# A change to a kernel

A Trainium2 kernel in Tile. Each change is traced through the code before it is run; then its result is given, and at the end why.

## The inputs

From the reference program:

~~~python
D_MODEL = 1024
BATCH = 1
SEQ = 512
DEPTH = 2
CHUNK = 64
PE_DIM = 256
EPS = 1e-6
M_HEADS = 4
M_DK = 256
M_DV = 256
M_QK = M_HEADS * M_DK
M_V = M_HEADS * M_DV
CONV_K = 4
R_HEADS = 4
R_DK = 256
R_DV = 512
R_QK = R_HEADS * R_DK
R_V = R_HEADS * R_DV
ROPE_BASE = 10000.0
D_FF = 4 * D_MODEL
IN_SIZES = (M_QK, M_QK, M_V, M_V, M_HEADS, M_HEADS, R_QK, R_QK, R_V, R_V, D_MODEL, D_MODEL)
N_IN = M_QK * 2 + M_V * 2 + M_HEADS * 2 + R_QK * 2 + R_V * 2 + D_MODEL * 2
F_GATE_OFFSET = M_QK * 2 + M_V * 2 + M_HEADS
kernel_name = "hybrid_mlstm_retention_griffin_block"
_drawn_inputs = setup_inputs
def setup_inputs(seed: int = 0) -> dict:
    key = jax.random.key(seed)
    ks = jax.random.split(key, 24)
    f32 = jnp.float32
    def nrm(k, shape, scale):
        return jax.random.normal(k, shape, f32) * scale
    def gain(k, shape):
        return 1.0 + 0.05 * jax.random.normal(k, shape, f32)
    b_in = nrm(ks[4], (DEPTH, N_IN), 0.02)
    f_bias = jnp.linspace(3.0, 6.0, M_HEADS, dtype=f32)[None, :] + nrm(ks[5], (DEPTH, M_HEADS), 0.1)
    b_in = b_in.at[:, F_GATE_OFFSET:F_GATE_OFFSET + M_HEADS].set(f_bias)
    return {
        "x": nrm(ks[0], (BATCH, SEQ, D_MODEL), 1.0),
        "p": nrm(ks[1], (DEPTH, BATCH, SEQ, PE_DIM), 1.0),
        "norm1_g": gain(ks[2], (DEPTH, D_MODEL)),
        "w_in": nrm(ks[3], (DEPTH, D_MODEL, N_IN), D_MODEL ** -0.5),
        "b_in": b_in,
        "conv_w": nrm(ks[6], (DEPTH, CONV_K, 2 * M_QK), CONV_K ** -0.5),
        "conv_b": nrm(ks[7], (DEPTH, 2 * M_QK), 0.02),
        "m_norm_g": gain(ks[8], (DEPTH, M_V)),
        "r_norm_g": gain(ks[9], (DEPTH, R_V)),
        "w_bm": nrm(ks[10], (DEPTH, M_V, D_MODEL), M_V ** -0.5),
        "w_br": nrm(ks[11], (DEPTH, R_V, D_MODEL), R_V ** -0.5),
        "w_out": nrm(ks[12], (DEPTH, D_MODEL, D_MODEL), D_MODEL ** -0.5),
        "norm2_g": gain(ks[13], (DEPTH, D_MODEL)),
        "w_ff1": nrm(ks[14], (DEPTH, D_MODEL, D_FF), D_MODEL ** -0.5),
        "b_ff1": nrm(ks[15], (DEPTH, D_FF), 0.02),
        "w_ff2": nrm(ks[16], (DEPTH, D_FF, D_MODEL), D_FF ** -0.5),
        "b_ff2": nrm(ks[17], (DEPTH, D_MODEL), 0.02),
        "norm3_g": gain(ks[18], (DEPTH, D_MODEL)),
        "w_pe_gate": nrm(ks[19], (DEPTH, D_MODEL, D_MODEL), D_MODEL ** -0.5),
        "w_pe": nrm(ks[20], (DEPTH, PE_DIM, D_MODEL), PE_DIM ** -0.5),
        "final_g": gain(ks[21], (D_MODEL,)),
    }
def setup_inputs(seed=0):
    import zlib
    import numpy as np
    out = dict(_drawn_inputs(seed))
    spreads = {}
    factors = {'conv_b': 8.0, 'm_norm_g': 3.27, 'r_norm_g': 2.972, 'b_ff2': 3.229, 'norm3_g': 7.145}
    for name, (base, spread) in spreads.items():
        noise = np.random.default_rng([zlib.crc32(name.encode()), seed]).standard_normal(out[name].shape)
        drawn = base * np.exp(spread * noise) if base else spread * noise
        out[name] = __import__('jax').numpy.asarray(drawn.astype(out[name].dtype))
    for name, factor in factors.items():
        out[name] = (out[name] * factor).astype(out[name].dtype)
    return out
~~~

## The kernel

This version passes the check below. Parts that the changes do not touch are left out, as marked.

~~~python
from contextlib import ExitStack
import numpy as np
import concourse.bass as bass
import concourse.tile as tile
from concourse import mybir
F32 = mybir.dt.float32
F32R = mybir.dt.float32r
AF = mybir.ActivationFunctionType
OP = mybir.AluOpType
SYNC = mybir.DependencyInfo(mybir.DependencyClass.Sync, mybir.DependencyReason.DATA)
ORDER = mybir.DependencyInfo(mybir.DependencyClass.NoSync, mybir.DependencyReason.DATA)
P = 128
T = 512
NT = T // P
D = 1024
KT = D // P
L = 2
H = 4
EPS = 1e-6
Q = 512
S = 256
UN = 1024
LOOK = 2
WARM = 20
NTMP = 6
RAWS = 4
PIECES = 3
PAD = 48
LAST = 4
SIGN = (1.0, -1.0)
CQ, CK, CV, CO, CI, CF = 0, 1024, 2048, 3072, 4096, 4100
CRQ, CRK, CRV, CRG, CGM, CGR = 4104, 5128, 6152, 8200, 10248, 11272
_B = {}
# ... lines 34 to 39 left out
NB = _nb
def ff_order():
    seq = [("f", 0, p) for p in range(4)]
    for b in range(3):
        seq.append(("f", b + 1, 0))
        seq += [("o", b, p) for p in range(4)]
        seq += [("f", b + 1, p) for p in range(1, 4)]
    return seq, [("o", 3, p) for p in range(4)]
PRODUCTS = {"P1": ("A", 0, 0), "P5": ("A", 1, 4), "P2": ("B", 0, 2), "P6": ("B", 1, 5), "P3": ("C", 0, 6),
            "P7": ("C", 1, 3), "P4": ("D", 0, 1)}
PIECE = {"A": ("B11", "t1"), "C": ("B22", "t3"), "B": ("B21",), "D": ()}
GIVEN = ("B11", "B12", "B21", "B22")
MADE = {"t1": ("B12", "B11"), "t3": ("B12", "B22"), "t2": ("t1", "B22"), "t4": ("t2", "B21")}
WIDE = {"P1": ("B11", 0), "P5": ("t1", 4), "P6": ("t2", 5), "P2": ("B21", 2), "P7": ("t3", 3), "P3": ("B22", 6),
        "P4": ("t4", 1)}
TURNS = [(x, u) for x in ("P1", "P5") for u in range(2)] + [(x, u) for u in range(2) for x in ("P6", "P2")]
TURNS += [(x, u) for x in ("P7", "P3", "P4") for u in range(2)]
HALVES = [(WIDE[x][0], u) for x, u in TURNS]
STEP, SHARE = 4.5, 0.7
TIME = {"PAIR": (9.9, 3.9), "WIDE": (5.45, 2.7)}
def parts_of(u):
    return {"PAIR": list(PIECE), "WIDE": HALVES}.get(u[0], [0])
READY = {"P1": 2, "P4": 2, "P5": 3, "P2": 4, "P6": 4, "P3": 4, "P7": 5}
def is_wide(g):
    return g[1][:2] == "rv"
def MADE_OF(g):
    return ("t1", "t3", "t2") if is_wide(g) else ("t1", "t3")
# ... lines 67 to 69 left out
        def rqk(h):
            return [("w_in", 0, c + k * 256) for k in (h, h + 1) for c in (CRQ, CRK)]
        def rg(h):
            return [("w_in", 0, CRG + h * 512 + 256 * p) for p in range(4)]
# ... lines 74 to 84 left out
def unit_list(i):
    u = [("IF",)]
    def t8(w, col, row=0):
        u.append(("T8", w, row, col))
    def v(col):
        for k in range(4):
            u.append(("V", k, col))
    def pair(g, p):
        u.append(("PAIR", (i, g), p))
    def mqk(h):
        for d in range(2):
            t8("w_in", CQ + h * 256 + d * P)
        for d in range(2):
            t8("w_in", CK + h * 256 + d * P)
    def mo(h):
        for d in range(2):
            t8("w_in", CO + h * 256 + d * P)
    def rqk(h):
        for a in range(2):
            pair(f"rqk{h // 2 * 2}", h % 2 * 2 + a)
    def rg(h):
        for a in range(2):
            pair(f"rg{h // 2 * 2}", h % 2 * 2 + a)
    def full(w, col=0, row=0, lo=0, hi=8):
        for c in range(lo, hi):
            t8(w, col + c * P, row)
# ... lines 111 to 122 left out
    mo(3)
    u.append(("WIDE", (i, "rv0"), 0))
    full("w_bm", 0, 0, 0, 4)
    rqk(0)
# ... lines 127 to 130 left out
    rg(0)
    u.append(("WIDE", (i, "rv2"), 0))
    rqk(2)
    rg(1)
# ... lines 135 to 141 left out
    full("w_out")
    def pairs(seq):
        for kind, b, p in seq:
            if kind == "f":
                t8("w_ff1", b * 1024 + 256 * p)
                t8("w_ff1", b * 1024 + 256 * p + P)
            else:
                pair(f"ff{b}", p)
    pairs(ff_order()[0])
    u.append(("PE", 0))
    u.append(("PE", 1))
    pairs(ff_order()[1])
    full("w_pe_gate")
    return u
def build(ctx, tc, ins, out):
    nc = tc.nc
    ve, ac, gp, te = nc.vector, nc.scalar, nc.gpsimd, nc.tensor
    units = [u for i in range(L) for u in unit_list(i)]
    NU = len(units)
    def pool(name, bufs, **kw):
        return ctx.enter_context(tc.tile_pool(name=name, bufs=bufs, **kw))
    def phase(name, side, bufs=1):
        return tc.alloc_tile_pool(name=name, bufs=bufs, side=side, reuse_waits="tile")
# ... lines 165 to 167 left out
    padp.tile([P, PAD], F32, name="pad")
    wpool = pool("w", PIECES)
    bpool = pool("big", 1)
    opool = pool("one", 1)
    psum = pool("ps", 8, space=bass.MemoryType.PSUM)
    cur = {}
    def shift(pl, side, start):
        if (side == "left") == start:
            pl.tile([P, 16 if start else 48], F32, name="shift", tag="shift")
# ... lines 177 to 179 left out
    bm_dram = tc.dram_tile([L, KT, P, T], F32, name="bm_spill")
    rv_dram = tc.dram_tile([L, 2, NT, P, T], F32, name="rv_spill")
    bc = cpool.tile([P, L, NB], F32, name="bc")
    nc.scalar.dma_start(bc[:, 0, :], ins["vecs"][0])
    ident = cpool.tile([P, P], F32, name="ident")
    ones_r = cpool.tile([P, P], F32R, name="ones_r")
    ones = ones_r.bitcast(F32)
    gp.memset(ones, 1.0)
    nhalf = cpool.tile([P, NT], F32, name="nhalf")
    gp.memset(nhalf, -0.5)
    def ps(name):
        return psum.tile([P, T], F32, name=name, tag="ps")
    def tmp(name, dt=F32):
        return cur["tmp"].tile([P, T], dt, name=name, tag="t", bufs=cur["ntmp"])
    def split(src, hi_ap, lo_ap):
        a = ac.activation(hi_ap, src, AF.Copy)
        return a, ve.tensor_sub(lo_ap, src, hi_ap.bitcast(F32))
    def in_order(kind, *new):
        for a, b in zip(cur.get(kind, ()), new):
            tc.add_manual_dep(b.ins, a.ins.name, ORDER, reason="order of the weights")
        cur[kind] = new
    index, given, sums = {}, {}, {}
    at = {"unit": 0, "credit": -12.0, "prep": 0, "load": 0, "whole": 0, "step": 0, "wpairs": 0, "wwide": 0}
    for g, v in groups().items():
        index[g] = len(index)
# ... lines 205 to 211 left out
    def block(g, x):
        return given[g, x] if x in GIVEN else sums[g, x]
    def flat(a):
        return a.rearrange("a p q -> (a p q)").rearrange("(r w) -> r w", r=P)
    def sum_steps():
        out = []
        for g in index:
            out += [(g, "t1", 0), (g, "t3", 0), (g, "t1", 1), (g, "t3", 1)]
            if is_wide(g):
                out += [(g, "t2", 0), (g, "t2", 1)]
        return out
    steps = sum_steps()
    made = {g: 0 for g in index}
    def step():
        g, x, a = steps[at["step"]]
        at["step"] += 1
        made[g] += 1
        kw = {"accum_op": OP.add} if a else {}
        dma = gp.dma_start(flat(block(g, x)), flat(block(g, MADE[x][a])), max_dma_last_dim=4096, **kw)
        tc.add_manual_dep(dma.ins, cur["mm"].ins.name, SYNC, reason="pace of the sums")
    def tick(kind=None):
        t, load = TIME.get(kind, (5.45, 1.5))
        at["credit"] += SHARE * t - load
        while at["step"] < len(steps) and at["credit"] >= 0:
            at["credit"] -= STEP * len(groups()[steps[at["step"]][0]]) / 4 if not is_wide(steps[at["step"]][0]) else STEP
            step()
    def next_unit():
        n = at["unit"]
        at["unit"] += 1
        tick(units[n][0])
        return n
    order = [(n, x) for n, u in enumerate(units) for x in parts_of(u)]
    place = {x: k for k, x in enumerate(order)}
    loads = [(n, x) for n, x in order if x != "D" and x not in (("t4", 0), ("t4", 1))]
    raws, pieces, kept = {}, {}, {}
    formed = {}
    room = unit_list(0).index(("T8", "w_out", 0, 0))
    cur["room"], cur["more"] = (), None
    def fill_raws(most=RAWS + 1):
        while at["load"] < len(loads) and len(raws) + len(kept) < most:
            n, x = loads[at["load"]]
            r = None
            if n in cur["room"] and cur["more"] not in raws:
                cur["more"] = n, x
                r = cur["low"].tile([P, UN], F32, name=f"wr{at['load']}", tag="wrx", bufs=1)
            elif len(raws) - (cur["more"] in raws) >= RAWS:
                break
            raws[n, x] = r = r or wpool.tile([P, UN], F32, name=f"wr{at['load']}", tag="wr", bufs=RAWS)
            if x:
                _, g, p = units[n]
                assert made[g] == 2 * len(MADE_OF(g)), (g, made[g], at["unit"])
                if is_wide(g):
                    in_order("load", nc.sync.dma_start(r, block(g, x[0])[x[1]]))
                else:
                    for k, y in enumerate(PIECE[x]):
                        in_order("load", nc.sync.dma_start(r[:, k * Q:(k + 1) * Q], block(g, y)[p]))
            else:
                in_order("load", nc.sync.dma_start(r, ins["wstream"][at["whole"]]))
                at["whole"] += 1
            at["load"] += 1
    def prep_next():
        n, x = order[at["prep"]]
        at["prep"] += 1
        fill_raws()
        w = Q if x == "D" else UN
        pl = cur["last"] if n >= NU - LAST else wpool
        kw = {"tag": "d", "bufs": 2} if x == "D" else {"tag": "l", "bufs": 2 * LAST} if pl is not wpool else {
            "tag": "w", "bufs": 2 * PIECES}
        wide = isinstance(x, tuple)
        nm = f"{x[0]}{x[1]}" if wide else x
        out_ = [pl.tile([P, w], F32R, name=f"w{a}{n}_{nm}", **kw) for a in "hl"]
        r = formed.pop((n, x), None)
        if r is None:
            r = raws.pop((n, x))
        in_order("prep", *split(r[:, :w], *out_))
        pieces[n, x] = out_
        if x == "A" or wide and x[0] == "t2":
            kept[n, x] = r
        elif x == "C":
            ve.tensor_tensor(raws[n, "B"][:, Q:], kept.pop((n, "A"))[:, Q:], r[:, :Q], OP.add)
# ... lines 292 to 294 left out
        elif wide and x[0] == "B21":
            t = cur["br"].tile([P, UN], F32, name=f"t4{n}_{x[1]}", tag=("ph", "pl")[x[1]])
            ve.tensor_tensor(t, kept.pop((n, ("t2", x[1]))), r, OP.add)
            formed[n, ("t4", x[1])] = t
    def ready(k):
        while at["prep"] < min(len(order), k + 1):
            prep_next()
    def unit(kind):
        n = next_unit()
        assert units[n][0] == kind, (units[n], kind)
        ready(place[n, 0] + LOOK)
        return units[n], *pieces.pop((n, 0))
    def mm3(o, sh, sl, mh, ml, first, last):
        te.matmul(o, sh, mh, start=first, stop=False)
        te.matmul(o, sh, ml, start=False, stop=False)
        cur["mm"] = te.matmul(o, sl, mh, start=False, stop=last)
    def t8(act, name):
        _, wh, wl = unit("T8")
        o = ps(name)
        for k in range(KT):
            s = slice(k * P, (k + 1) * P)
            mm3(o, wh[:, s], wl[:, s], act[0][k], act[1][k], k == 0, k == KT - 1)
            if k == 3:
                flush()
        return o
    def acts(pl, name):
        hi, lo = [], []
        for k in range(KT):
            hi.append(pl.tile([P, T], F32R, name=f"{name}h{k}", tag="ah", bufs=KT))
            lo.append(pl.tile([P, T], F32R, name=f"{name}l{k}", tag="al", bufs=KT))
        return hi, lo
    later = []
    def flush():
        while later:
            later.pop()()
    def run_pair(name, act, done):
# ... lines 331 to 333 left out
        def product(x):
# ... lines 335 to 349 left out
            done(x, o)
        def last():
            product("P4")
            for w in PIECE:
                del pieces[n, w]
# ... lines 355 to 360 left out
    def run_wide(name, act, done, mid=None):
        n = next_unit()
        assert units[n][0] == "WIDE", units[n]
        bank = {}
        for x, u in TURNS:
            y, j = WIDE[x]
            if u and x != "P6":
                tick("WIDE")
            if (x, u) == ("P6", 0):
                flush()
            if (x, u) == ("P7", 0) and mid:
                mid()
            b = {"P2": "b", "P5": "c", "P3": "c"}.get(x, "a")
            first = x in ("P1", "P2", "P5")
            if first and u == 0:
                bank[b] = [ps(f"{name}{b}{t}") for t in range(2)]
            ready(place[n, (y, u)] + LOOK)
            wh, wl = pieces.pop((n, (y, u)))
            for k in (2 * u, 2 * u + 1):
                h, l = act[k](j)
                s = slice(k % 2 * T, (k % 2 + 1) * T)
                f, e = first and k == 0, k == 3
                for t in range(2):
                    ts = slice(t * P, (t + 1) * P)
                    o = bank[b][t]
                    te.matmul(o, h[:, ts], wh[:, s], start=f, stop=False, skip_group_check=True)
                    te.matmul(o, h[:, ts], wl[:, s], start=False, stop=False, skip_group_check=True)
                    cur["mm"] = te.matmul(o, l[:, ts], wh[:, s], start=False, stop=e, skip_group_check=True)
            if u:
                for t in range(2):
                    done(x, t, bank[b][t])
    def pair_tiles(name, act, consume, y=None):
# ... lines 393 to 410 left out
        run_pair(name, act, done)
    def pair_operand(name, st, hi, lo):
        v = st.rearrange("p (q t) -> p q t", t=S)
        ve.tensor_tensor(v[:, 4:6, :], v[:, 1:3, :], v[:, 0:1, :].to_broadcast([P, 2, S]), OP.subtract)
        ve.scalar_tensor_tensor(v[:, 6, :], v[:, 5, :], -1.0, v[:, 1, :], OP.mult, OP.subtract)
        ve.scalar_tensor_tensor(v[:, 7, :], v[:, 6, :], -1.0, v[:, 3, :], OP.mult, OP.subtract)
        split(st[:, 4 * S:8 * S], hi[:, 3 * S:7 * S], lo[:, 3 * S:7 * S])
    def pair_quarters(st, hi, lo):
        split(st[:, S:4 * S], hi[:, 0:3 * S], lo[:, 0:3 * S])
    def operand_sums(name, t, hi, lo, u=None):
        u = u or [tmp(f"{name}u{a}") for a in range(2)]
        a, b = slice(0, S), slice(S, T)
        ve.tensor_tensor(u[0][:, a], t[0][:, b], t[0][:, a], OP.subtract)
        ve.tensor_tensor(u[0][:, b], t[1][:, a], t[0][:, a], OP.subtract)
        ve.scalar_tensor_tensor(u[1][:, a], u[0][:, b], -1.0, t[0][:, b], OP.mult, OP.subtract)
        ve.scalar_tensor_tensor(u[1][:, b], u[1][:, a], -1.0, t[1][:, b], OP.mult, OP.subtract)
        for a in range(2):
            split(u[a], hi[a], lo[a])
    def sevenfold(act, sums):
        def parts(k):
            def get(j):
                if j < 3:
                    a, c = ((2 * k, 1), (2 * k + 1, 0), (2 * k + 1, 1))[j]
                    return [t[a][:, c * S:(c + 1) * S] for t in act]
                a, c = 2 * k + (j - 3) // 2, (j - 3) % 2
                return [t[a][:, c * S:(c + 1) * S] for t in sums]
            return get
        return [parts(k) for k in range(4)]
    class Norm:
        def __init__(self, name, i, gain, act=None, j0=0, j1=NT):
            self.name, self.i, self.gain = name, i, gain
            self.n = j1 - j0
            self.s = slice(j0 * P, j1 * P)
            self.half = "2" if j0 else ""
            self.act = act
            self.sum = None
        def col(self, k):
            o, _ = _B[self.gain]
            return bc[:, self.i, o + k:o + k + 1]
        def tile(self, k, x):
            self.operand(k, x)
            self.square(k, x)
        def operand(self, k, x):
            hi, lo = self.act[0][k], self.act[1][k]
            ac.activation(hi, x, AF.Copy, scale=self.col(k))
            ve.scalar_tensor_tensor(lo, x, self.col(k), hi.bitcast(F32), OP.mult, OP.subtract)
        def square(self, k, x, pool=False):
            w = self.n * P
            x = x[:, self.s]
            if self.sum is None:
                pl = cur["last"] if self.half else opool
                sq = pl.tile([P, w if self.half else T], F32, name=f"{self.name}sum", tag="ssum", bufs=1)[:, :w]
            else:
                sq = tmp(f"{self.name}sq{k}")[:, :w]
            if pool:
                gp.tensor_tensor(sq, x, x, OP.mult)
            else:
                ac.activation(sq, x, AF.Square)
            if self.sum is None:
                self.sum = sq
            elif k == KT - 1 and self.n < NT:
                self.tail = sq
            elif k == KT - 1:
                ve.tensor_tensor(self.sum, self.sum, sq, OP.add)
            else:
                gp.tensor_tensor(self.sum, self.sum, sq, OP.add)
        def finish(self):
            n = self.name
            o = ps(f"{n}ss")
            for j in range(self.n):
                s = slice(j * P, (j + 1) * P)
                te.matmul(o[:, 2 * j:2 * j + 2], self.sum[:, s], ones[:, 0:2], start=True, stop=self.n == NT)
                if self.n < NT:
                    te.matmul(o[:, 2 * j:2 * j + 2], self.tail[:, s], ones[:, 0:2], start=False, stop=True)
            ms = cols.tile([P, NT], F32, name=f"{n}ms", tag="ms")[:, 0:self.n]
            ve.tensor_scalar(ms, o[:, 0:2 * self.n].rearrange("p (j e) -> p j e", e=2)[:, :, 0], 1.0 / D, EPS,
                             OP.mult, OP.add)
            self.c = cols.tile([P, NT], F32, name=f"{n}rc", tag="rc")
            gp.tensor_tensor(self.c[:, 0:self.n], ms, nhalf[:, 0:self.n], OP.pow)
        def whole(self):
            w = self.n * P
            d = tmp(f"{self.name}d")[:, :w]
            for j in range(self.n):
                s = slice(j * P, (j + 1) * P)
                ve.tensor_scalar(d[:, s], ident, self.c[:, j:j + 1], None, OP.mult)
            self.b = ps(f"{self.name}rp")[:, :w]
            te.matmul(self.b, ones, d, start=True, stop=True)
        def spread(self):
# ... lines 499 to 503 left out
                s = slice(j * P, (j + 1) * P)
                ve.tensor_scalar(dh[:, s], ident, self.c[:, j:j + 1], None, OP.mult)
                ve.scalar_tensor_tensor(dl[:, s], ident, self.c[:, j:j + 1], dh[:, s].bitcast(F32), OP.mult, OP.subtract)
            o = ps(f"{n}rp")
            te.matmul(o[:, :w], ones_r, dh, start=True, stop=False)
            te.matmul(o[:, :w], ones_r, dl, start=False, stop=True)
            pl = cur["last"] if self.half else opool
            self.b = pl.tile([P, w if self.half else T], F32, name=f"{n}rb", tag="rb", bufs=1)[:, :w]
            ac.activation(self.b, o[:, :w], AF.Copy)
    def bcol(i, n, k):
        o, _ = _B[n]
        return bc[:, i, o + k:o + k + 1]
    def rows_split_v(i, h, nm, n_, j, o, rc, bvt, vh, vl):
        t = tmp(f"{nm}v{j}")
# ... lines 518 to 521 left out
        if n_ == 2:
            d_h = vh[:, 0:516].rearrange("p (h c) -> p h c", c=258)
            d_l = vl[:, 0:516].rearrange("p (h c) -> p h c", c=258)
            gp.memset(d_h[:, :, 256:257].bitcast(F32), 1.0)
            gp.memset(d_h[:, :, 257:258].bitcast(F32), 0.0)
            gp.memset(d_l[:, :, 256:258].bitcast(F32), 0.0)
            s = t[:, :T].rearrange("p (h c) -> p h c", c=256)
            d_h, d_l = d_h[:, :, 0:256], d_l[:, :, 0:256]
# ... lines 530 to 533 left out
    def values(i, nm, act, rc, bv_ap, n_, mid=None):
# ... lines 535 to 537 left out
        for u in range(4):
            _, wh, wl = unit("V")
            if u == 1:
                flush()
            if u == 2 and mid:
                mid()
            for kk in range(2):
# ... lines 545 to 551 left out
        vh = [cur["low"].tile([P, 576], F32R, name=f"{nm}vh{j}", tag="vh", bufs=NT) for j in range(NT)]
        vl = [cur["low"].tile([P, 576], F32R, name=f"{nm}vl{j}", tag="vl", bufs=NT) for j in range(NT)]
# ... lines 554 to 556 left out
    def scores(nm, qh, ql, kh, kl, decay):
        flush()
        ph = cur["br"].tile([P, 1280], F32R, name=f"{nm}ph", tag="ph")
        pl = cur["br"].tile([P, 1280], F32R, name=f"{nm}pl", tag="pl")
# ... lines 561 to 575 left out
    def attend(nm, pt, vh, vl, c0, n, num):
        ph, pl, offs = pt
        for j in range(NT):
            o = ps(f"{nm}a{j}")
            for i in range(j + 1):
                s = slice(offs[i] + (j - i) * P, offs[i] + (j - i + 1) * P)
                mm3(o[:, :n], ph[:, s], pl[:, s], vh[i][:, c0:c0 + n], vl[i][:, c0:c0 + n], i == 0, i == j)
            ac.activation(num[:, j, :], o[:, :n], AF.Copy)
            if j == 0:
                flush()
    def head_stats(nm, num, dv):
        st = cols.tile([P, NT, 6], F32, name=f"{nm}st", tag="st")
        mv = cols.tile([P, NT, 2], F32, name=f"{nm}mv", tag="mv")
        for j in range(NT):
            ve.bn_stats(st[:, j, :], num[:, j, 0:dv])
            ve.bn_aggr(mv[:, j, :], st[:, j, :])
        return mv
    def head_scale(nm, num, dv, mv, sc):
        for j in range(NT):
            ve.tensor_scalar(num[:, j, 0:dv], num[:, j, 0:dv], mv[:, j, 0:1], sc[:, j:j + 1], OP.subtract, OP.mult)
    def back(nm, num, v):
        o = ps(f"{nm}t{v}")
        for j in range(NT):
            te.transpose(o[:, j * P:(j + 1) * P], num[:, j, v * P:(v + 1) * P], ident)
        return o
    def gated(nm, o, nrm, func, bias):
        g = tmp(f"{nm}g")
        if nrm:
            ve.tensor_tensor(g[:, :T], o, nrm.b, OP.mult)
            o = g[:, :T]
        ac.activation(g[:, :T], o, func, bias=bias)
        return g
    def gate_out(nm, gs, num, gcols, y, k0):
        for v, g in enumerate(gs):
            o = back(nm, num, v)
            ve.scalar_tensor_tensor(g[:, :T], o, gcols[v], g[:, :T], OP.mult, OP.mult)
            split(g[:, :T], y[0][k0 + v], y[1][k0 + v])
    def gate_rows(i, o, nrm):
        n = f"l{i}g"
        b = bcol(i, "bif", 0)
        F_, I_ = slice(32, 32 + H), slice(0, H)
# ... lines 617 to 645 left out
        rr = cur["br"].tile([P, T], F32R, name=n + "rr", tag="rr")[0:32 + H]
# ... lines 647 to 649 left out
        c = cur["br"].tile([P, 1280], F32, name=n + "c", tag="ph")
# ... lines 651 to 664 left out
    def gate_cols(i, c, m):
        n = f"l{i}g"
        I_ = slice(0, H)
# ... lines 668 to 672 left out
        ct = cpool.tile([P, 40], F32, name=n + "ct", tag="ct")
        ve.tensor_copy(ct, tp[:, 0:40])
        em = cpool.tile([P, NT, H], F32, name=n + "em", tag="em")
        ac.activation(em, tp[:, 40:56].rearrange("p (j h) -> p j h", h=H), AF.Exp, scale=-1.0)
        return ct, em
    def big(name, dt):
        return [bpool.tile([P, T], dt, name=f"{name}{k}", tag="big", bufs=KT) for k in range(KT)]
    x = big("x0", F32)
    xa_pool = phase("xa0", "right")
# ... lines 682 to 684 left out
    n1 = Norm("l0n1", 0, "g1", acts(xa_pool, "l0n1"))
# ... lines 686 to 696 left out
    for i in range(L):
# ... lines 698 to 704 left out
        sel = cur["br"].tile([P, H, P], F32R, name=f"l{i}sel", tag="sel")[0:32 + H]
# ... lines 706 to 712 left out
        negb = cols.tile([P, 16], F32, name=f"l{i}negb", tag="negb")
        gp.tensor_scalar(negb, bc[:, i, ob:ob + 16], -1.0, None, OP.mult)
        cbp = cols.tile([P, 16], F32, name=f"l{i}cbp", tag="cbp")
# ... lines 716 to 720 left out
        fix = cols.tile([P, 3, 16], F32, name=f"l{i}fix", tag="fix", bufs=1)
# ... lines 722 to 751 left out
        def qk_tiles(nm):
            t = [[cur["low"].tile([P, T], F32R, name=f"{nm}{a}{b}{d}", tag=f"qk{b}", bufs=4)
                  for b in "hl"] for a in "qk" for d in range(2)]
            return ([t[0][0], t[1][0]], [t[0][1], t[1][1]], [t[2][0], t[3][0]], [t[2][1], t[3][1]])
        def m_qk(h, act, nrm, between=None):
            nm = f"l{i}m{h}"
            qk = qk_tiles(nm)
            for d in range(4):
                o = t8(act, f"{nm}z{d}")
                conv_evac(o, f"{nm}{d}", 8 * (d // 2) + 2 * h + d % 2, qk[2 * (d // 2)][d % 2],
                          qk[2 * (d // 2) + 1][d % 2], d < 2, nrm)
                if between:
                    between(d)
            return qk
        def m_scores(h, qk):
# ... lines 767 to 769 left out
            rb = cur["br"].tile([P, T], F32, name=f"{nm}rb", tag="dec")
            ac.activation(rb, o, AF.Copy)
            def decay(a):
                w = T - a * P
                d = tmp(f"{nm}D{a}")
                x_ = 4 * gblk[a, a] + h
                ve.tensor_scalar(d[:, 0:P], rb[:, a * P:(a + 1) * P], gct[:, x_:x_ + 1], 0.0, OP.add, OP.min)
                ac.activation(d[:, 0:P], d[:, 0:P], AF.Exp)
                for j in range(a + 1, NT):
                    x_ = 4 * gblk[a, j] + h
                    ac.activation(d[:, (j - a) * P:(j - a + 1) * P], rb[:, j * P:(j + 1) * P], AF.Exp,
                                  bias=gct[:, x_:x_ + 1])
                gp.affine_select(d[:, 0:P], d[:, 0:P], [[1, P]], OP.is_ge, 0.0, base=0, channel_multiplier=-1)
                return d[:, :w]
            return scores(nm, qk[0], qk[1], qk[2], qk[3], decay)
        def m_attend(h, pt, vv):
            nm = f"l{i}m{h}"
            num = cur["low"].tile([P, NT, 512], F32, name=f"{nm}num", tag="num")
            num = num.rearrange("p a b -> p (a b)")[:, 0:NT * 258].rearrange("p (j c) -> p j c", c=258)
            attend(nm, pt, vv[0], vv[1], (h % 2) * 258, 258, num)
            q = cols.tile([P, NT], F32, name=f"{nm}q", tag="den")
# ... lines 791 to 796 left out
            hv = cols.tile([P, NT], F32, name=f"{nm}hv", tag="hv")
# ... lines 798 to 801 left out
        def m_gates(h, act, nrm):
            return [gated(f"l{i}m{h}o{v}", t8(act, f"l{i}m{h}o{v}"), nrm, AF.Sigmoid, bcol(i, "bo", 2 * h + v))
                    for v in range(2)]
        def m_back(h, gs, num):
            gate_out(f"l{i}m{h}o", gs, num, [bcol(i, "gmn", 2 * h + v) for v in range(2)], ym, 2 * h)
        def r_qk(h):
            nm = f"l{i}r{h}"
            qk = qk_tiles(nm)
            def rope(a, bn):
                b = [bcol(i, bn, 2 * h + d) for d in range(2)]
                def consume(y):
                    for d in range(2):
                        u = tmp(f"{nm}{bn}u{d}")
                        w = tmp(f"{nm}{bn}w{d}")
                        ve.scalar_tensor_tensor(u, y[0], b[0], trig[d], OP.add, OP.mult)
                        ve.scalar_tensor_tensor(w, y[1], b[1], trig[1 - d], OP.subtract, OP.mult)
                        ve.tensor_tensor(u, u, w, (OP.add, OP.subtract)[d])
                        split(u, qk[2 * a][d], qk[2 * a + 1][d])
                return consume
            for a, bn in ((0, "brq"), (1, "brk")):
                pair_tiles(f"{nm}{bn}", xs, rope(a, bn))
            return qk
        def r_scores(h, qk):
            dg = cur["br"].tile([P, T], F32, name=f"l{i}r{h}dg", tag="dec")
            nc.scalar.dma_start(dg, ins["decay"][h])
            return scores(f"l{i}r{h}", qk[0], qk[1], qk[2], qk[3], lambda a: dg[:, 0:T - a * P])
        def r_attend(h, pt, vv):
            nm = f"l{i}r{h}"
            num = cur["low"].tile([P, NT, 512], F32, name=f"{nm}num", tag="num")
            attend(nm, pt, vv[0], vv[1], 0, 512, num)
            mv = head_stats(nm, num, 512)
            hv = cols.tile([P, NT], F32, name=f"{nm}hv", tag="hv")
            gp.tensor_scalar(hv, mv[:, :, 1], EPS, None, OP.add)
            gp.tensor_tensor(hv, hv, nhalf, OP.pow)
            head_scale(nm, num, 512, mv, hv)
            return num
        def r_gates(h, w, gs):
            def consume(g):
                for d in range(2):
                    ac.activation(g[d], g[d], AF.Silu, bias=bcol(i, "brg", 4 * h + 2 * w + d), scale=SIGN[d])
                    gs[2 * w + d] = g[d]
            pair_tiles(f"l{i}r{h}o{w}", xs, consume)
        def r_out(h, num, y, gs=None):
            nm = f"l{i}r{h}o"
            if gs is None:
                gs = {}
                r_gates(h, 0, gs)
            r_gates(h, 1, gs)
            for v in range(4):
                o = back(nm, num, v)
                if v == 0:
                    flush()
                ve.scalar_tensor_tensor(gs[v], o, bcol(i, "grn", 4 * h + v), gs[v], OP.mult, OP.mult)
                split(gs[v], y[0][(4 * h) % 8 + v], y[1][(4 * h) % 8 + v])
        def gm_gates(p):
            def consume(g):
                for d in range(2):
                    ac.activation(g[d], g[d], AF.Sigmoid, bias=bcol(i, "bgm", 2 * p + d), scale=SIGN[d])
                    gm[2 * p + d] = g[d]
            pair_tiles(f"l{i}bgm{p}", xs, consume)
        def gm_tile(c, act, nrm):
            g = gated(f"l{i}bgm{c}", t8(act, f"l{i}bgm{c}"), nrm, AF.Sigmoid, bcol(i, "bgm", c))
            nc.scalar.dma_start(gm_dram[i, c], g)
        low = cur["br"].tile([P, KT, T], F32R, name=f"l{i}xnl", tag="xn")
        xn = [None] * KT, [low[:, k, :] for k in range(KT)]
        def xn_tile(k, x=x):
            t = tmp(f"l{i}xnr{k}")
            ve.scalar_tensor_tensor(t, x[k], n1.col(k), n1.b, OP.mult, OP.mult)
            xn[0][k] = bpool.tile([P, T], F32R, name=f"l{i}xnh{k}", tag="big", bufs=KT)
            split(t, xn[0][k], xn[1][k])
        def xs_sums(k):
            t = [tmp(f"l{i}xsr{k}{a}") for a in range(2)]
            for a in range(2):
                ve.tensor_tensor(t[a], *[v[2 * k + a].bitcast(F32) for v in xn], OP.add)
            operand_sums(f"l{i}xs{k}", t, *[v[2 * k:2 * k + 2] for v in xs_t])
        def bias_rows(off):
            return bass.AP(tensor=ins["bv"].tensor, offset=i * 3072 + off, ap=[[0, P], [1, T]])
        def mv_vals(pr, act, rc, mid=None):
            return values(i, f"l{i}m{pr}", act, rc, bias_rows(pr * 512), 2, mid)
        def value_tiles(nm):
            return [[cur["low"].tile([P, 576], F32R, name=f"{nm}v{a}{j}", tag=f"v{a}", bufs=NT) for j in range(NT)]
                    for a in "hl"]
        def rv_vals(h, mid=None):
# ... lines 885 to 888 left out
            y = [[cur["low"].tile([P, T], F32, name=f"{nm}y{d}{j}", tag="qk" + "hl"[d], bufs=4) for j in range(NT)]
                 for d in range(2)]
            v = value_tiles(nm)
            def head0(j):
                split(y[0][j], v[0][j][:, :T], v[1][j][:, :T])
            def head1(j):
                gp.dma_start(rv_dram[i, h // 2, j], y[1][j])
            def done(x, t, o):
                a, b = t, 2 + t
                if x == "P1":
                    ve.tensor_tensor(y[0][b], o, bv[0], OP.add)
                elif x == "P2":
                    ve.tensor_tensor(y[0][b], o, y[0][b], OP.add)
                    head0(b)
                elif x == "P4":
                    ve.tensor_tensor(y[0][a], o, bv[0], OP.add)
                    head0(a)
                elif x == "P5":
                    ve.tensor_tensor(y[1][a], o, bv[1], OP.subtract)
                elif x == "P6":
                    ve.tensor_tensor(y[1][b], o, bv[1], OP.subtract)
                elif x == "P3":
                    ve.scalar_tensor_tensor(y[1][b], o, -1.0, y[1][b], OP.mult, OP.subtract)
                    head1(b)
                else:
                    ve.scalar_tensor_tensor(y[1][a], o, -1.0, y[1][a], OP.mult, OP.subtract)
                    head1(a)
            run_wide(f"{nm}v", xs, done, mid)
            return v
        def rv_load(h):
            v = value_tiles(f"l{i}r{h}")
            for j in range(NT):
                t = tmp(f"l{i}r{h}vr{j}")
                gp.dma_start(t, rv_dram[i, h // 2, j])
                split(t, v[0][j][:, :T], v[1][j][:, :T])
            return v
        ym = acts(cur["br"], f"l{i}ym")
        qk = qk_tiles(f"l{i}m0")
        held = []
        for d in range(4):
            o = t8(xa, f"l{i}m0z{d}")
            if d == 1:
                n1.finish()
            if d == 2:
                n1.spread()
                grows, grow_c, grow_m, gblk = gate_rows(i, og, n1)
                for o_, a in held:
                    conv_evac(o_, *a)
            a = (f"l{i}m0{d}", 8 * (d // 2) + d % 2, qk[2 * (d // 2)][d % 2], qk[2 * (d // 2) + 1][d % 2], d < 2, n1)
            if d < 2:
                held.append((o, a))
            else:
                conv_evac(o, *a)
        vv = mv_vals(0, xa, n1.c)
        gct, gem = gate_cols(i, grow_c, grow_m)
        gm = {}
        for c in range(2):
            gm_tile(c, xa, n1)
        pt = m_scores(0, qk)
        qk = m_qk(1, xa, n1, xn_tile)
        num = m_attend(0, pt, vv)
        gs = m_gates(0, xa, n1)
        xn_tile(4)
        gm_tile(2, xa, n1)
        xn_tile(5)
        m_back(0, gs, num)
        xn_tile(6)
        xn_tile(7)
        xa_pool.release()
        xs_pool = phase(f"xs{i}", act_side)
        shift(xs_pool, act_side, True)
# ... lines 960 to 967 left out
        vv = mv_vals(1, xn, None, lambda: m_back(1, gs, num))
# ... lines 969 to 971 left out
        xs_sums(2)
        num = m_attend(2, pt, vv)
        gs = m_gates(2, xn, None)
        gm_tile(3, xn, None)
# ... lines 976 to 978 left out
        gs = m_gates(3, xn, None)
        num = m_attend(3, pt, vv)
        vv = rv_vals(0, lambda: m_back(3, gs, num))
        trig = [cur["br"].tile([P, T], F32, name=f"l{i}{n}", tag=g) for n, g in (("cos", "sel"), ("sin", "rr"))]
        for t, n in zip(trig, ("cos", "sin")):
            nc.scalar.dma_start(t, ins[n])
        def bm_tile(c):
            if c < 4:
                gm[c] = tmp(f"l{i}gml{c}")
                nc.scalar.dma_start(gm[c], gm_dram[i, c])
            o = t8(ym, f"l{i}bm{c}")
            g = gm.pop(c)
            ve.tensor_tensor(g, o, g, OP.mult)
            nc.scalar.dma_start(bm_dram[i, c], g)
# ... lines 993 to 996 left out
            gm_gates(p)
            bm_tile(2 * p)
            bm_tile(2 * p + 1)
        pt = r_scores(0, qk)
        qk = r_qk(1)
        num = r_attend(0, pt, vv)
        gs = {}
        r_gates(0, 0, gs)
        vv = rv_load(1)
        pt = r_scores(1, qk)
        yr = acts(cur["br"], f"l{i}yr0")
        r_out(0, num, yr, gs)
        num = r_attend(1, pt, vv)
        vv = rv_vals(2)
        qk = r_qk(2)
        gs = {}
        r_gates(1, 0, gs)
        pt = r_scores(2, qk)
        r_out(1, num, yr, gs)
        num = r_attend(2, pt, vv)
        qk = r_qk(3)
        for c in range(KT):
            o = t8(yr, f"l{i}br0{c}")
            t = tmp(f"l{i}brs{c}")
            ac.activation(t[:, :T], o, AF.Copy)
            nc.scalar.dma_start(br_dram[i, c], t[:, :T])
        vv = rv_load(3)
        pt = r_scores(3, qk)
        yr = acts(cur["br"], f"l{i}yr1")
        r_out(2, num, yr)
        num = r_attend(3, pt, vv)
        r_out(3, num, yr)
        mh, ml = [], []
        gr = {}
        def gr_gates(p):
            def consume(g):
                for d in range(2):
                    ac.activation(g[d], g[d], AF.Sigmoid, bias=bcol(i, "bgr", 2 * p + d), scale=SIGN[d])
                    gr[2 * p + d] = g[d]
            pair_tiles(f"l{i}gr{p}", xs, consume)
        for c in range(KT):
# ... lines 1038 to 1046 left out
            ve.tensor_tensor(u, u, t, OP.add)
            tg, nn = ("qk", T) if c < 4 else ("v", 576)
            hh = cur["low"].tile([P, nn], F32R, name=f"l{i}mh{c}", tag=f"{tg}h", bufs=4)
            ll = cur["low"].tile([P, nn], F32R, name=f"l{i}ml{c}", tag=f"{tg}l", bufs=4)
            split(u, hh[:, :T], ll[:, :T])
            mh.append(hh[:, :T])
            ml.append(ll[:, :T])
        cur["br"].release()
        xs_pool.release()
        if i == L - 1:
            x_pool = phase("x", act_side)
            whole = x_pool.tile([P, KT, T], F32, name=f"l{i}x", tag="x")
# ... lines 1059 to 1064 left out
        n2 = Norm(f"l{i}n2", i, "g2", acts(n2_pool, f"l{i}n2"))
        for c in range(KT):
            o = t8((mh, ml), f"l{i}wo{c}")
            ve.tensor_tensor(x[c], o, x[c], OP.add)
            n2.tile(c, x[c])
# ... lines 1070 to 1074 left out
        def ff1(b, p):
            nm = f"l{i}f{b}{p}"
            hid[b, p] = [cur["ff"].tile([P, 7 * S], F32R, name=f"l{i}h{a}{b}{p}", tag=f"h{a}", bufs=5) for a in "hl"]
            st = cur["ff"].tile([P, 8 * S], F32, name=nm + "st", tag="st", bufs=2)
            def evac(d, o):
                a = st[:, d * T:(d + 1) * T]
                ve.tensor_tensor(a, o, n2.b, OP.mult)
                ac.activation(a, a, AF.Relu, bias=bcol(i, "bf1", 8 * b + 2 * p + d))
                ac.activation(a, a, AF.Square)
            o = t8(n2.act, f"{nm}0")
            if b == 0 and p == 0:
                n2.finish()
                o1 = t8(n2.act, f"{nm}1")
                n2.spread()
                evac(0, o)
                evac(1, o1)
            else:
                evac(0, o)
                evac(1, t8(n2.act, f"{nm}1"))
            pair_quarters(st, *hid[b, p])
            pair_operand(nm, st, *hid[b, p])
        def tile3(c):
            n3.tile(c, x[c])
        def ff2(b, p):
            started = set()
            def add(q, o, op):
                y = x[2 * p + q // 2][:, (q % 2) * S:(q % 2 + 1) * S]
                if b == 0 and q not in started:
                    started.add(q)
                    ve.scalar_tensor_tensor(y, y, bcol(i, "bf2", 2 * p + q // 2), o, OP.add, op)
                else:
                    ve.tensor_tensor(y, y, o, op)
            def done(x_, o):
                if x_ in ("P1", "P2"):
                    add(1, o, OP.add)
                elif x_ == "P5":
                    add(2, o, OP.subtract)
                elif x_ in ("P6", "P3"):
                    add(3, o, OP.subtract)
                elif x_ == "P7":
                    add(2, o, OP.subtract)
                elif x_ == "P4":
                    add(0, o, OP.add)
                    if b == 3 and p == 3:
                        tile3(6)
                        tile3(7)
                if b == 3 and p and x_ in ("P6", "P7"):
                    tile3(2 * p - 2 + (x_ == "P7"))
            def parts(k):
                h, l = hid[b, k]
                return lambda j: (h[:, j * S:(j + 1) * S], l[:, j * S:(j + 1) * S])
            run_pair(f"l{i}o{b}{p}", [parts(k) for k in range(4)], done)
        first, rest = ff_order()
        for kind, b, p in first:
            if kind == "o":
                ff2(b, p)
                continue
            if (b, p) == (3, 1):
                pth, ptl = [cur["ff"].tile([P, 2, T], F32R, name=f"l{i}pt{a}", tag=f"h{a}", bufs=5) for a in "hl"]
                for k in range(2):
                    t = tmp(f"l{i}ptr{k}")
                    nc.scalar.dma_start(t, ins["pT"][i, k])
                    split(t, pth[:, k, :], ptl[:, k, :])
            ff1(b, p)
        n2_pool.release()
        n3_pool = phase(f"n3{i}", act_side)
        n3 = Norm(f"l{i}n3", i, "g3", acts(n3_pool, f"l{i}n3"))
        pe = n3_pool.tile([P, KT, T], F32, name=f"l{i}pe", tag="pe")
        for u in range(2):
            _, wh, wl = unit("PE")
            for c in range(4):
                o = ps(f"l{i}pe{u}{c}")
                for k in range(2):
                    s = slice((2 * c + k) * P, (2 * c + k + 1) * P)
                    mm3(o, wh[:, s], wl[:, s], pth[:, k, :], ptl[:, k, :], k == 0, k == 1)
                ac.activation(pe[:, 4 * u + c, :], o, AF.Copy)
        for _, b, p in rest:
            ff2(b, p)
        flush()
        shift(cur["ff"], ph_side, False)
        cur["ff"].release()
        last = i == L - 1
        if last:
            cur["last"] = phase("last", ph_side, LAST)
        else:
            xa_pool = phase(f"xa{i + 1}", ph_side)
        cur["tmp"], cur["ntmp"] = phase(f"pg{i}", ph_side), 7
        nn = ([Norm(f"l{i}n4{a}", i, "gf", None, 2 * a, 2 * a + 2) for a in range(2)] if last
              else [Norm(f"l{i + 1}n1", i + 1, "g1", acts(xa_pool, f"l{i + 1}n1"))])
        def pe_evac(o, c, s, nn):
            w = s.stop - s.start
            t = tmp(f"l{i}pgt{c}_{s.start}")[:, :w]
            ve.tensor_tensor(t, o[:, :w], n3.b[:, s], OP.mult)
            ac.activation(t, t, AF.Sigmoid)
            ve.tensor_tensor(t, t, pe[:, c, s], OP.mult)
            ve.tensor_tensor(x[c][:, s], x[c][:, s], t, OP.add)
            for n in nn:
                if last:
                    n.square(c, x[c])
                else:
                    n.tile(c, x[c])
        for c in range(KT - LAST if last else KT):
            o = t8(n3.act, f"l{i}pg{c}")
            if c == 0:
                n3.finish()
                held = o
                continue
            if c == 1:
                n3.spread()
                pe_evac(held, 0, slice(0, T), nn)
                if not last:
                    nc.scalar.dma_start(xs_dram[0], x[0])
            pe_evac(o, c, slice(0, T), nn)
            if not last:
                nc.scalar.dma_start(xs_dram[c], x[c])
        n1 = nn[0]
        if not last:
            cur["tmp"].release()
            n3_pool.release()
    def final(n, c0, c1):
        v = whole[:, c0:c1, n.s]
        ve.tensor_tensor(v, v, n.b.rearrange("p (a t) -> p a t", a=1).to_broadcast([P, c1 - c0, n.n * P]), OP.mult)
        nc.sync.dma_start(out[c0:c1, :, n.s].rearrange("c p t -> p c t"), v)
# ... lines 1198 to 1227 left out
    def put(x):
        k = x.shape[0] // P
        blocks.append(x.reshape(k, P, -1).transpose(1, 0, 2).reshape(P, -1))
# ... lines 1231 to 1265 left out
        def put(n, x, off=0):
            o, _ = _B[n]
            x = x.reshape(-1, P).T
            v[i, :, o + off:o + off + x.shape[1]] = x
# ... lines 1270 to 1292 left out
def _tables():
    inv = (10000.0 ** (-np.arange(0, 256, 2) / 256.0)).astype(np.float32)
    ang = np.arange(T, dtype=np.float32)[:, None] * inv[None, :]
    cos = np.ascontiguousarray(np.cos(ang).T.astype(np.float32))
    sin = np.ascontiguousarray(np.sin(ang).T.astype(np.float32))
    lg = np.log(np.float32(1.0) - np.exp2(np.float32(-5.0) - np.arange(H, dtype=np.float32))).astype(np.float32)
    df = np.arange(T)[None, :] - np.arange(P)[:, None]
    dec = np.stack([np.where(df >= 0, np.exp(np.maximum(df, 0) * np.float64(g)) / 16.0, 0.0) for g in lg])
    sel = np.zeros((H, H, P), np.float32)
    for h in range(H):
        sel[h, h, :] = 1.0
    return cos, sin, dec.astype(np.float32), sel
def kernel(**inputs):
# ... lines 1306 to 1322 left out
    aps = {n: nc.dram_tensor(n, v.shape, mybir.dt.from_np(v.dtype), kind="ExternalInput").ap()
           for n, v in arrays.items()}
    out = nc.dram_tensor("out", (KT, P, T), F32, kind="ExternalOutput").ap()
# ... lines 1326 to 1331 left out
~~~

## The check

Each version is built for the chip and then run in the instruction-level simulator with its race detector on. The run must end, and the outputs must be finite and agree with the reference within bounds. A version can fail by a data race, a semaphore race, a deadlock, NaN or inf, wrong values, a read of memory that it has not written, or a refusal by the build. The simulator fills memory that was never written with NaN and refuses most reads of bytes that still belong to an earlier tile. Tile gives a tile its slot at its first write; tiles of one tag take their slots in the order in which the code first writes them, while other ready work may be reordered; a deadlock over slots is found when the kernel is built. The race detector takes semaphore waits and drains, with what follows from them, as order. Queue order serves between TensorE's matmuls and transposes, except in the row-tile case below; on another engine it does not order a compute instruction's write after an earlier compute instruction's read, whatever the distance. It also counts as data races, when nothing orders them, two engines on one PSUM bank and 32-partition quadrant, reads included; two matmuls from different row tiles of one tiling mode into one bank and quadrant; and two Pool instructions in which different Q7 cores both read or both write the same 16 partitions, the cores being counted from each operand's start partition. A wait on an engine's compute instruction covers its earlier compute instructions. Most reads of SBUF or PSUM bytes last written under another tensor's name are refused, padding included.

## Change 1, to the kernel above

~~~diff
--- before.py
+++ after.py
@@ -149,8 +149,8 @@
                 pair(f"ff{b}", p)
     pairs(ff_order()[0])
     u.append(("PE", 0))
+    pairs(ff_order()[1])
     u.append(("PE", 1))
-    pairs(ff_order()[1])
     full("w_pe_gate")
     return u
 def build(ctx, tc, ins, out):
@@ -247,14 +247,22 @@
     formed = {}
     room = unit_list(0).index(("T8", "w_out", 0, 0))
     cur["room"], cur["more"] = (), None
-    def fill_raws(most=RAWS + 1):
+    wide0 = unit_list(0).index(("WIDE", (0, "rv0"), 0))
+    heads = [n + i * NU // L for i in range(L) for n in range(wide0, room)]
+    cur["next"] = None
+    def norm_tile():
+        return opool.tile([P, 2 * T], F32, name="nr", tag="nr", bufs=1)
+    def fill_raws(most=RAWS + 2):
         while at["load"] < len(loads) and len(raws) + len(kept) < most:
             n, x = loads[at["load"]]
             r = None
-            if n in cur["room"] and cur["more"] not in raws:
+            if n in heads and x and cur["next"] not in raws and cur["next"] not in kept:
+                cur["next"] = n, x
+                r = norm_tile()
+            elif n in cur["room"] and cur["more"] not in raws:
                 cur["more"] = n, x
                 r = cur["low"].tile([P, UN], F32, name=f"wr{at['load']}", tag="wrx", bufs=1)
-            elif len(raws) - (cur["more"] in raws) >= RAWS:
+            elif len(raws) - (cur["more"] in raws) - (cur["next"] in raws) >= RAWS:
                 break
             raws[n, x] = r = r or wpool.tile([P, UN], F32, name=f"wr{at['load']}", tag="wr", bufs=RAWS)
             if x:
@@ -437,7 +445,8 @@
             return get
         return [parts(k) for k in range(4)]
     class Norm:
-        def __init__(self, name, i, gain, act=None, j0=0, j1=NT):
+        def __init__(self, name, i, gain, act=None, j0=0, j1=NT, own=None):
+            self.own = own
             self.name, self.i, self.gain = name, i, gain
             self.n = j1 - j0
             self.s = slice(j0 * P, j1 * P)
@@ -458,8 +467,11 @@
             w = self.n * P
             x = x[:, self.s]
             if self.sum is None:
-                pl = cur["last"] if self.half else opool
-                sq = pl.tile([P, w if self.half else T], F32, name=f"{self.name}sum", tag="ssum", bufs=1)[:, :w]
+                if self.half:
+                    sq = cur["last"].tile([P, w], F32, name=f"{self.name}sum", tag="ssum", bufs=1)
+                else:
+                    self.own = self.own or norm_tile()
+                    sq = self.own[:, 0:w]
             else:
                 sq = tmp(f"{self.name}sq{k}")[:, :w]
             if pool:
@@ -507,8 +519,7 @@
             o = ps(f"{n}rp")
             te.matmul(o[:, :w], ones_r, dh, start=True, stop=False)
             te.matmul(o[:, :w], ones_r, dl, start=False, stop=True)
-            pl = cur["last"] if self.half else opool
-            self.b = pl.tile([P, w if self.half else T], F32, name=f"{n}rb", tag="rb", bufs=1)[:, :w]
+            self.b = self.own[:, T:T + w]
             ac.activation(self.b, o[:, :w], AF.Copy)
     def bcol(i, n, k):
         o, _ = _B[n]
@@ -915,13 +926,14 @@
                     head1(a)
             run_wide(f"{nm}v", xs, done, mid)
             return v
-        def rv_load(h):
+        def rv_fetch(h):
             v = value_tiles(f"l{i}r{h}")
             for j in range(NT):
-                t = tmp(f"l{i}r{h}vr{j}")
-                gp.dma_start(t, rv_dram[i, h // 2, j])
-                split(t, v[0][j][:, :T], v[1][j][:, :T])
+                gp.dma_start(v[1][j][:, :T].bitcast(F32), rv_dram[i, h // 2, j])
             return v
+        def rv_split(v):
+            for hi, lo in zip(*v):
+                split(lo[:, :T].bitcast(F32), hi[:, :T], lo[:, :T])
         ym = acts(cur["br"], f"l{i}ym")
         qk = qk_tiles(f"l{i}m0")
         held = []
@@ -1000,10 +1012,11 @@
         pt = r_scores(0, qk)
         qk = r_qk(1)
         num = r_attend(0, pt, vv)
+        vv = rv_fetch(1)
         gs = {}
         r_gates(0, 0, gs)
-        vv = rv_load(1)
         pt = r_scores(1, qk)
+        rv_split(vv)
         yr = acts(cur["br"], f"l{i}yr0")
         r_out(0, num, yr, gs)
         num = r_attend(1, pt, vv)
@@ -1014,14 +1027,15 @@
         pt = r_scores(2, qk)
         r_out(1, num, yr, gs)
         num = r_attend(2, pt, vv)
+        vv = rv_fetch(3)
         qk = r_qk(3)
         for c in range(KT):
             o = t8(yr, f"l{i}br0{c}")
             t = tmp(f"l{i}brs{c}")
             ac.activation(t[:, :T], o, AF.Copy)
             nc.scalar.dma_start(br_dram[i, c], t[:, :T])
-        vv = rv_load(3)
         pt = r_scores(3, qk)
+        rv_split(vv)
         yr = acts(cur["br"], f"l{i}yr1")
         r_out(2, num, yr)
         num = r_attend(3, pt, vv)
@@ -1138,9 +1152,9 @@
             ff1(b, p)
         n2_pool.release()
         n3_pool = phase(f"n3{i}", act_side)
-        n3 = Norm(f"l{i}n3", i, "g3", acts(n3_pool, f"l{i}n3"))
+        n3 = Norm(f"l{i}n3", i, "g3", acts(n3_pool, f"l{i}n3"), own=n2.own)
         pe = n3_pool.tile([P, KT, T], F32, name=f"l{i}pe", tag="pe")
-        for u in range(2):
+        def embed(u):
             _, wh, wl = unit("PE")
             for c in range(4):
                 o = ps(f"l{i}pe{u}{c}")
@@ -1148,9 +1162,12 @@
                     s = slice((2 * c + k) * P, (2 * c + k + 1) * P)
                     mm3(o, wh[:, s], wl[:, s], pth[:, k, :], ptl[:, k, :], k == 0, k == 1)
                 ac.activation(pe[:, 4 * u + c, :], o, AF.Copy)
+                if c == 1:
+                    flush()
+        embed(0)
         for _, b, p in rest:
             ff2(b, p)
-        flush()
+        embed(1)
         shift(cur["ff"], ph_side, False)
         cur["ff"].release()
         last = i == L - 1
@@ -1160,7 +1177,7 @@
             xa_pool = phase(f"xa{i + 1}", ph_side)
         cur["tmp"], cur["ntmp"] = phase(f"pg{i}", ph_side), 7
         nn = ([Norm(f"l{i}n4{a}", i, "gf", None, 2 * a, 2 * a + 2) for a in range(2)] if last
-              else [Norm(f"l{i + 1}n1", i + 1, "g1", acts(xa_pool, f"l{i + 1}n1"))])
+              else [Norm(f"l{i + 1}n1", i + 1, "g1", acts(xa_pool, f"l{i + 1}n1"), own=n3.own)])
         def pe_evac(o, c, s, nn):
             w = s.stop - s.start
             t = tmp(f"l{i}pgt{c}_{s.start}")[:, :w]
~~~

### Trace

1. The diff, in order.
 - `unit_list`: the four `("o", 3, p)` pairs move between `PE 0` and `PE 1`; this alters the order of weight units.
 - `fill_raws`: `heads`, `cur["next"]` and `norm_tile()` appear; tag `nr` in `opool`, bufs 1, [128, 1024] F32; `most` goes from 5 to 6.
 - `Norm.__init__`: new argument `own`.
 - `Norm.square`: the first square goes to `own[:, 0:w]`, or to `cur["last"]` for the second half.
 - `Norm.spread`: `self.b = self.own[:, T:T + w]`.
 - `rv_load` becomes `rv_fetch` (DMA into the `vl` tiles) plus `rv_split` (in place), with moved calls for heads 1 and 3.
 - `n3` takes `n2.own`; `embed(u)` splits the PE loop around `rest`; flush sits at `c == 1`.
 - The next layer's `n1` takes `n3.own`; the two last norms take nothing.

2. Unit order against code order. The list is now pairs(first), PE 0, o(3,0..3), PE 1, `w_pe_gate`. The code runs first, `embed(0)`, the `rest` loop, `embed(1)`, then the gate t8s. `assert units[n][0] == kind` is met. `pth`/`ptl` use tag `h{a}` with bufs 5, and `hid[3, 0..3]` are the other four, so they live through `embed(1)`, ahead of `cur["ff"].release()`.

3. Deferred P4 of the pair (3,3). Is it emitted before anything needs it? `embed(1)` calls `unit("PE")`, which makes sure that PE 1 and two gate units are prepped, then flushes after `c == 1`. P4 reads piece `D`, in its own tag `d`, so tag `w` is not blocked by it. `tile3(6)` and `tile3(7)` run inside that flush, before `n3.finish()`. Closed by `if c == 1: flush()`. The left-out body of `run_pair` is not guessed at.

4. `rv_fetch`. The DMA writes `v[1][j][:, :T].bitcast(F32)` from an F32 DRAM tile: equal dtypes, no cast, Pool queue. The earlier `vl` tiles are last read in `attend` of head 0 (or 2), which is written before the fetch, so slot order agrees with code order. Between fetch and split, `r_gates`, `r_qk`, the br0 t8s and `r_scores` use tags t, ph, pl, qk and dec, never vh or vl.

5. `rv_split`. `ac.activation(hi, lo as F32)` then `ve.tensor_sub(lo, lo, hi)`. The output covers exactly its first input, element on element; two F32 tensors have no 2-port mode (the Trainium skill, "VectorE: DVE Perf Modes", gives `tensor_tensor` only the 1× and 2×_1P programs), so the halves are not interleaved. The ACT read and the DVE write of `lo` are in one tracked tile. `attend` reads columns 0 to 511, all written. This closes.

6. Weights in `nr`. UN = 1024 = 2T, so the shape fits. `heads` runs from WIDE rv0 to the first `w_out` unit, and `i * NU // L` shifts by one list length. A new piece is taken only if the old one is in neither `raws` nor `kept`. With `most` = 6, at most four raws lie in `wr` beyond the one in `nr`, plus one kept; the passing code could also have four raws and one kept. Whether the load one piece earlier always meets `made[g]` depends on `groups`, which is left out.

7. Does a head piece take `nr` while `n1.b` is still read? `n1.b` is last read by `xn_tile(7)`, before `xa_pool.release()`. The rv0 unit comes after the second value units, heads 2 and 3 and `mo(3)`; the load looks ahead by about six pieces. Closed for both layers. At the other end the pieces of the last `gr` pair are prepped before the w_out t8s are finished, and `n2.tile(0, ...)` comes after the first of those; the old piece's reads do not depend on n2.

8. `n2` to `n3` in one tile. n3's sum overwrites columns 0:512 from `tile3(0)` in ff2(3,1), after `n2.finish()` has read them. `n2.b` in 512:1024 is read by `ff1` only, all before `rest`, and `n3.spread()` writes there later. Layer 1's `n1` takes the same tile: its sum follows `n3.finish()`, and its `b` is written in the next layer after all `pe_evac` reads of `n3.b`. Closed.

9. The last layer. `nn` holds `Norm("l1n40", ..., 0, 2)` and `Norm("l1n41", ..., 2, 4)`, neither with `own`. For n40, `j0` is 0, so `self.half` is "" and the first square does `self.own = self.own or norm_tile()`. That is a second tile of tag `nr`, bufs 1. Who holds the slot? `n2.own` of layer 1, shared by n3, and `n3.b` is its right half.

10. Is `n3.b` still to be read then? `pe_evac(held, 0, ...)` multiplies by `n3.b`, then calls `n.square(0, x[0])`, which first writes the new tile. After it `pe_evac` for c = 1, 2, 3 reads `n3.b[:, s]` in the loop, and columns 4 to 7 follow in the left-out lines. So the first write of n40's sum waits for the release of a tile whose remaining readers are written later. Before the change `ssum` and `rb` were separate tags, and n3's sum was free after `n3.finish()`; `rb` was a different slot.

11. Can the later readers go ahead? They do not read n40's sum directly, so the question is the temporaries. `cur["ntmp"]` is 7. For k = 1, n40's `sq` is `tmp(...)`, read only by `gp.tensor_tensor(self.sum, self.sum, sq, OP.add)`, which needs the blocked first square. It therefore keeps its slot. c = 1, 2, 3 keep three; k = 4, 5, 6 keep three more; k = 7 (`self.tail`) waits for `finish`, whose matmul group starts on `self.sum`, and keeps the seventh.

12. `pe_evac` takes `t = tmp(...)` before each read of `n3.b`. If any half of columns 4 to 7 is evacuated after n40's k = 7 square, which the slice argument `s` and the lists of norms suggest (first half, then second), all seven slots are held and `t` has none. The ring is closed: `t` waits for a held `sq`; the `sq` waits for n40's sum; the sum waits for `n3.b`'s last read; that read waits for `t`. Tags are first written in code order, so no later work can slip by. If the second half were finished first, one slot would remain and the ring might open; those lines are left out.

13. `spread` on n41: `self.own` stays None, so a call would fail at `self.own[:, T:T + w]`. `whole()` exists and sets `self.b` without `own`; which one is called lies in left-out lines, so this stays a lesser possibility.

14. Weighing. The fetch, the head pieces and the n2/n3 sharing close. The `nr` slot asked for by n40 while `n3.b` is live is wrong on the printed lines, and seven temporaries match seven stranded squares. The forecast is a deadlock over slots, found when the kernel is built; a refusal from `own` being None or from the `made` assert ranks below it.

Verdict before the run: it deadlocks (chance of passing: 10 in 100).

### Result

The version deadlocked.

~~~text
DeadlockException: Deadlock detected!
Tile nr_22693 (needed by I-22694, InstActivation from kernel.py::480) is waiting for a slot of tag 'nr' (without tag= or offset=, a tile's tag is its name) of pool 'one' (bufs=1); all of that tag's slots are held by nr_18994.
Tile l1pgt4_256_22971 (needed by I-22972, InstTensorTensor from kernel.py::1184) is waiting for a slot of tag 't' of pool 'pg1' (bufs=7); all of that tag's slots are held by l1n40sq1_22702, l1n40sq2_22744, l1n40sq3_22784, l1n40sq4_22832, l1n40sq5_22866, l1n40sq6_22900, l1n40sq7_22934.
If the tiles on a line above must be live at the same time, raise bufs= for their tag or give some of them another tag.
  line 1343, in kernel: with tile.TileContext(nc) as tc:
~~~

## Trying a fix

Steps 9 to 12 found it: `nr_22693` is the sum of `l1n40`, `nr_18994` is the tile that n2 and n3 share, and `l1pgt4_256_22971` meets seven squares, `l1n40sq1` to `l1n40sq7`. The first half should take `n3.own`, whose left columns are free after `n3.finish()`.

~~~diff
--- before.py
+++ after.py
@@ -1177,5 +1177,5 @@
             xa_pool = phase(f"xa{i + 1}", ph_side)
         cur["tmp"], cur["ntmp"] = phase(f"pg{i}", ph_side), 7
-        nn = ([Norm(f"l{i}n4{a}", i, "gf", None, 2 * a, 2 * a + 2) for a in range(2)] if last
+        nn = ([Norm(f"l{i}n4{a}", i, "gf", None, 2 * a, 2 * a + 2, own=(n3.own, None)[a]) for a in range(2)] if last
               else [Norm(f"l{i + 1}n1", i + 1, "g1", acts(xa_pool, f"l{i + 1}n1"), own=n3.own)])
         def pe_evac(o, c, s, nn):
~~~

No second `nr` tile is asked for, so the squares drain. A spread of n40 would write columns 512 to 767; the first-half reads of `n3.b` there precede `l1n40sq7`, and the second half reads 768 to 1023. n41 keeps no `own`; the trace reached scheduling, so it likely uses `whole()`. No space is added. The remaining risk is a second fault that the deadlock hid, in the moved fetches or the head pieces. Chance of passing: 79 in 100.

The patched version passed the check.

The pass confirms that handing `n3.own` to the first half alone lets the build schedule and the outputs agree; it settles nothing about a chip. The patch cures the fault and leaves the rest of change 1 as it was. "No second `nr` tile is asked for" holds for n40 only: the head pieces, `l0n1` and `n2` still call `norm_tile()`. That n41 "likely uses `whole()`" rests on left-out lines; the pass shows only that it needs no `own`.

## Why change 1 failed

The rule that decides it is in the message: a tile's first write waits while all slots of its tag are held, and tag `nr` has one slot. A slot is given back only after its tile's last access, and here the reads still to come needed temporaries that the waiting squares held. Before the change the sum had its own tag, `ssum`, already free after `n3.finish()`, while `n3.b` lay in `rb`.

On a chip. The build stops while the instructions are being ordered, so no program exists and nothing reaches a chip.

The trace in hindsight. The forecast was right. Steps 9 to 12 decided it: the second `nr` tile, the live `n3.b`, seven squares in seven slots. The message confirms the order of halves that step 12 took from the slice argument and left open because those lines are left out: the temporary starts at token 256, and its number comes after that of l1n40sq7.

Step 6's count, "at most four raws lie in `wr` beyond the one in `nr`, plus one kept", leaves out one holder: the test subtracts both `cur["more"]` and `cur["next"]`, so a piece in tag `wrx` may stand beside them, and `most` = 6 bounds the total.

Step 13's doubt, that n41 might call `spread` with `own` None, rested on left-out lines. The deadlock was raised at the `with tile.TileContext(nc) as tc:` line, where the instructions are ordered after all the code has been traced, so no such call failed; the patched version still gives n41 no `own`, and it passed. Step 6's assert on `made[g]` did not fire in either build.

To carry over. When separate tags are merged into one tile handed from owner to owner, check every constructor for one that gets no tile: its fallback allocation on a `bufs=1` tag waits for the last access of the old tile, so look whether that access comes later in the code and needs slots that the waiting work holds.
